# A change to a kernel

A Trainium2 kernel in Tile. Each change is traced through the code before it is run; then its result is given, and at the end why.

## The inputs

From the reference program:

~~~python
D_MODEL = 1024
BATCH = 1
SEQ = 1024
DEPTH = 1
CHUNK = 64
SGU_CHUNK = 128
SGU_WIDTH = D_MODEL // 2
SGU_GROUPS = 4
SGU_GROUP_DIM = SGU_WIDTH // SGU_GROUPS
MLSTM_WIDTH = D_MODEL // 2
MLSTM_HEADS = 4
MLSTM_V_DIM = MLSTM_WIDTH // MLSTM_HEADS
MLSTM_QK_DIM = MLSTM_V_DIM // 2
QK_TOTAL = MLSTM_HEADS * MLSTM_QK_DIM
CONV_WIDTH = 4
MIX_WIDTH = SGU_WIDTH + MLSTM_WIDTH
IN_WIDTH = 2 * SGU_WIDTH + 2 * QK_TOTAL + 2 * MLSTM_WIDTH + 2 * MLSTM_HEADS
D_FF = ((8 * D_MODEL // 3 + 127) // 128) * 128
EPS = 1e-6
kernel_name = "hybrid_sgu_mlstm_macaron_block"
_drawn_inputs = setup_inputs
def setup_inputs(seed: int = 0) -> dict:
    key = jax.random.key(seed)
    ks = jax.random.split(key, 24)
    def nrm(k, shape, scale):
        return jax.random.normal(k, shape, jnp.float32) * scale
    return {
        "x": nrm(ks[0], (BATCH, SEQ, D_MODEL), 1.0),
        "ffn1_norm": 1.0 + nrm(ks[1], (DEPTH, D_MODEL), 0.02),
        "ffn1_w_gate": nrm(ks[2], (DEPTH, D_MODEL, D_FF), D_MODEL ** -0.5),
        "ffn1_w_up": nrm(ks[3], (DEPTH, D_MODEL, D_FF), D_MODEL ** -0.5),
        "ffn1_w_down": nrm(ks[4], (DEPTH, D_FF, D_MODEL), D_FF ** -0.5),
        "mix_norm": 1.0 + nrm(ks[5], (DEPTH, D_MODEL), 0.02),
        "w_in": nrm(ks[6], (DEPTH, D_MODEL, IN_WIDTH), D_MODEL ** -0.5),
        "sgu_ln_g": 1.0 + nrm(ks[7], (DEPTH, SGU_WIDTH), 0.02),
        "sgu_ln_b": nrm(ks[8], (DEPTH, SGU_WIDTH), 0.02),
        "sgu_w": nrm(ks[9], (DEPTH, SGU_GROUPS, SGU_CHUNK, SGU_CHUNK), SGU_CHUNK ** -0.5),
        "sgu_b": 1.0 + nrm(ks[10], (DEPTH, SGU_GROUPS, SGU_CHUNK), 0.1),
        "conv_w": nrm(ks[11], (DEPTH, CONV_WIDTH, 2 * QK_TOTAL), CONV_WIDTH ** -0.5),
        "conv_b": nrm(ks[12], (DEPTH, 2 * QK_TOTAL), 0.02),
        "igate_b": nrm(ks[13], (DEPTH, MLSTM_HEADS), 0.1),
        "fgate_b": jnp.linspace(3.0, 6.0, MLSTM_HEADS, dtype=jnp.float32)[None, :]
                    + nrm(ks[14], (DEPTH, MLSTM_HEADS), 0.1),
        "mh_norm": 1.0 + nrm(ks[15], (DEPTH, MLSTM_WIDTH), 0.02),
        "w_out": nrm(ks[16], (DEPTH, MIX_WIDTH, D_MODEL), MIX_WIDTH ** -0.5),
        "ffn2_norm": 1.0 + nrm(ks[17], (DEPTH, D_MODEL), 0.02),
        "ffn2_w_gate": nrm(ks[18], (DEPTH, D_MODEL, D_FF), D_MODEL ** -0.5),
        "ffn2_w_up": nrm(ks[19], (DEPTH, D_MODEL, D_FF), D_MODEL ** -0.5),
        "ffn2_w_down": nrm(ks[20], (DEPTH, D_FF, D_MODEL), D_FF ** -0.5),
        "final_norm": 1.0 + nrm(ks[21], (D_MODEL,), 0.02),
    }
def setup_inputs(seed=0):
    import zlib
    import numpy as np
    out = dict(_drawn_inputs(seed))
    spreads = {}
    factors = {'ffn1_norm': 5.295,
     'mix_norm': 3.153,
     'sgu_ln_g': 89.904,
     'sgu_ln_b': 94.918,
     'conv_b': 37.14,
     'igate_b': 200.0,
     'mh_norm': 200.0,
     'ffn2_norm': 36.043,
     'final_norm': 20.845,
     'sgu_b': 14.236}
    for name, (base, spread) in spreads.items():
        noise = np.random.default_rng([zlib.crc32(name.encode()), seed]).standard_normal(out[name].shape)
        drawn = base * np.exp(spread * noise) if base else spread * noise
        out[name] = __import__('jax').numpy.asarray(drawn.astype(out[name].dtype))
    for name, factor in factors.items():
        out[name] = (out[name] * factor).astype(out[name].dtype)
    return out
~~~

## The kernel

This version passes the check below.

~~~python
from contextlib import ExitStack
import numpy as np
import concourse.bacc as bacc
import concourse.bass as bass
import concourse.tile as tile
from concourse import bass_utils, mybir
from concourse.masks import make_identity
F32 = mybir.dt.float32
F32R = mybir.dt.float32r
AF = mybir.ActivationFunctionType
ALU = mybir.AluOpType
PSUM = bass.MemoryType.PSUM
DRAM = bass.MemoryType.DRAM
P = 128
D = 1024
S = 1024
T = 512
NCH = S // T
KT = D // P
FF = 2816
NF = FF // P
NP = NF // 2
EPS = 1e-6
LNEXP = "natural_log_exp_and_others"
TABLES = {
    AF.Ln: LNEXP,
    AF.Exp: LNEXP,
    AF.Sqrt: "sqrt_and_others",
    AF.Silu: "silu_and_others",
    AF.Sigmoid: "sigmoid_and_others",
    AF.Gelu_apprx_tanh: "gelu_apprx_tanh_and_others",
}
NOSYNC = mybir.DependencyInfo(mybir.DependencyClass.NoSync, mybir.DependencyReason.DATA)
C_W = 32
C_B = 48
M_H = 52
G_B = 56
A_OF = {1: "A11", 2: "A12", 3: "S4", 4: "A22", 5: "S1", 6: "S2", 7: "S3"}
UNITS = ("A11", "A12", "A22", "S1", "S2", "S3", "S4")
GROUPS = ((0, 4), (4, 8), (8, 11))
STAGES = (5, 5, 7, 10, 12)
class Net:
    def __init__(self, ctx, tc, d):
        self.tc, self.nc, self.d = tc, tc.nc, d
        nc = self.nc
        def pool(name, bufs, **kw):
            return ctx.enter_context(tc.tile_pool(name=name, bufs=bufs, **kw))
        self.cp = pool("const", 1)
        self.big = pool("big", 14)
        self.xt = pool("xt", 17)
        self.st = pool("st", 3)
        self.pad = pool("pad", 1)
        self.dp = pool("dram", 1, space=DRAM)
        self.ones = self.cp.tile([P, P], F32R, name="ones")
        one = self.tmp("one", P)
        nc.vector.memset(one, 1.0)
        nc.vector.tensor_copy(self.ones, one)
        self.eps = self.cp.tile([P, 1], F32, name="eps")
        nc.vector.memset(self.eps, EPS)
        self.cols = self.cp.tile([P, d["cols"].shape[1]], F32, name="cols")
        nc.scalar.dma_start(self.cols, d["cols"])
        self.pad.tile([P, 48], F32, name="pad")
        self.ident = self.cp.tile([P, P], F32, name="ident")
        make_identity(nc, self.ident)
        self.mask = self.cp.tile([P, P], F32, name="mask")
        nc.gpsimd.memset(self.mask, 0.0)
        nc.gpsimd.affine_select(
            out=self.mask, in_=self.mask, compare_op=ALU.is_ge, fill=-1e30, base=0, pattern=[[1, P]], channel_multiplier=-1
        )
        self.loaded = None
        self.last_table = None
        self.turn = 0
        self.x = [[None] * KT for _ in range(NCH)]
    def ffn_pools(self, ctx):
        tc = self.tc
        self.rp = ctx.enter_context(tc.tile_pool(name="raw", bufs=5, reuse_waits="tile"))
        self.up = ctx.enter_context(tc.tile_pool(name="unit", bufs=4, reuse_waits="tile"))
        self.ps = ctx.enter_context(tc.tile_pool(name="ps", bufs=8, space=PSUM, reuse_waits="tile"))
    def mix_pools(self, ctx):
        tc = self.tc
        def pool(name, bufs, **kw):
            return ctx.enter_context(tc.tile_pool(name=name, bufs=bufs, reuse_waits="tile", **kw))
        self.rp = pool("mraw", 2)
        self.wp = pool("mw", 8)
        self.mp = pool("mix", 2)
        self.psg = pool("psg", 2, space=PSUM)
        self.psm = pool("psm", 3, space=PSUM)
        self.pss = pool("pss", 1, space=PSUM)
        self.wq = []
        self.wready = {}
        self.wcast, self.wsub = {}, {}
        self.wnext = 0
    def tmp(self, name, n=T):
        return self.xt.tile([P, T + 16], F32, tag="t", name=name)[:, 0:n]
    def after(self, ins, other):
        self.tc.add_manual_dep(ins.ins, other, NOSYNC, reason="not before its place")
    def table(self, out, in_, func, **kw):
        nc, tc = self.nc, self.tc
        name = TABLES[func]
        chain = []
        if name != self.loaded:
            self.loaded = name
            if name == LNEXP:
                chain.append(nc.scalar.preload_act_table_set(name))
        chain.append(nc.scalar.activation(out, in_, func, **kw))
        for ins in chain:
            if self.last_table is not None:
                tc.add_manual_dep(ins.ins, self.last_table, NOSYNC, reason="one table at a time")
            self.last_table = ins.ins.name
    def mm3(self, out, terms, start=True, stop=True):
        nc = self.nc
        n = len(terms)
        for i, (wh, wl, hh, hl) in enumerate(terms):
            nc.tensor.matmul(out, wh, hh, start=start and i == 0, stop=False, skip_group_check=True)
            nc.tensor.matmul(out, wh, hl, start=False, stop=False, skip_group_check=True)
            ins = nc.tensor.matmul(out, wl, hh, start=False, stop=stop and i == n - 1, skip_group_check=True)
        return ins
    def square(self, x, acc, pst, after=None):
        nc = self.nc
        if acc is None:
            acc = self.st.tile([P, T], F32, tag="s", name="acc")
            nc.scalar.activation(acc, x, AF.Square)
        else:
            sq = pst("sq")
            ins = nc.scalar.activation(sq, x, AF.Square)
            if after is not None:
                self.after(ins, after)
            nc.vector.tensor_add(acc, sq, acc)
        return acc
    def rstd(self, acc, hl, pst, pin=True):
        return self.rsqrt(self.total(self.hi_lo(acc, hl), pst, pin))
    def hi_lo(self, acc, hl):
        nc = self.nc
        hi, lo = hl[:, 0], hl[:, 1]
        nc.scalar.copy(hi, acc)
        nc.vector.tensor_sub(lo, acc, hi.bitcast(F32))
        return hi, lo
    def total(self, parts, pst, pin=True):
        nc = self.nc
        ps = pst("stat")
        for i, a in enumerate(parts):
            ins = nc.tensor.matmul(ps, self.ones, a, start=i == 0, stop=i == 1)
            if i == 0 and pin:
                self.tc.keep_in_program_order(ins)
        return ps
    def squares(self, c):
        nc = self.nc
        ps = self.fpsum("stat")
        for k in range(KT):
            if k % 4 == 0:
                sq = self.big.tile([P, 4, T], F32, tag="b", name="sq")
            nc.scalar.activation(sq[:, k % 4], self.x[c][k], AF.Square)
            if k % 2:
                pair = sq[:, k % 4 - 1]
                nc.vector.tensor_add(pair, pair, sq[:, k % 4])
                nc.tensor.matmul(ps, self.ones.bitcast(F32), pair, start=k == 1, stop=k == KT - 1)
        return ps
    def rsqrt(self, ps):
        nc = self.nc
        r = self.st.tile([P, T], F32, tag="s", name="rstd")
        q = self.st.tile([P, T], F32, tag="s", name="rsq")
        self.table(r, ps, AF.Ln, bias=self.eps, scale=1.0 / D)
        self.table(r, r, AF.Exp, scale=-0.5)
        nc.vector.tensor_mul(q, r, r)
        nc.vector.scalar_tensor_tensor(q, ps, D * EPS, q, op0=ALU.add, op1=ALU.mult)
        nc.vector.tensor_scalar(q, q, -0.5 / D, 1.5, op0=ALU.mult, op1=ALU.add)
        nc.vector.tensor_mul(r, r, q)
        return r
    def fpsum(self, name):
        return self.ps.tile([P, T], F32, tag="ps", name=name)
    def unit(self, name, tag=None):
        self.turn += 1
        return self.up.tile([P, 2, T], F32R, tag=tag or "uw"[self.turn % 2], name=name)
    def split(self, hi, lo, src, eng=None, after=None):
        nc = self.nc
        cast = nc.scalar.copy(hi, src)
        if after is not None:
            self.after(cast, after)
        (eng or nc.vector).tensor_sub(lo, src, hi.bitcast(F32))
        return cast.ins.name
    def load_x(self, src, k0=0, k1=KT, after=None):
        for c in range(NCH):
            for k in range(KT):
                t = self.tmp(f"x{c}{k}")
                ins = self.nc.sync.dma_start(t, src[c, :, k])
                if after is not None:
                    self.after(ins, after)
                self.x[c][k] = t
    def h_units(self, gcol, r):
        nc = self.nc
        self.h = {
            u: tuple(self.big.tile([P, 4, T], F32R, tag="b", name=f"{u}{s}") for s in ("h", "l")) for u in UNITS
        }
        def put(u, k, src, eng=None):
            self.split(self.h[u][0][:, k], self.h[u][1][:, k], src, eng)
        def norm(c, k):
            x = self.x[c][k]
            g = self.cols[:, gcol + k : gcol + k + 1]
            nc.vector.scalar_tensor_tensor(x, x, g, r[c], op0=ALU.mult, op1=ALU.mult)
            return x
        def first():
            for j, u in enumerate(("A11", "A12")):
                for k in range(4):
                    put(u, k, norm(0, 4 * j + k))
        def quads():
            x = self.x
            return [(x[0][k], x[0][4 + k], x[1][k], x[1][4 + k]) for k in range(4)]
        def s1():
            for k, (a11, a12, a21, a22) in enumerate(quads()):
                norm(1, k)
                norm(1, 4 + k)
                nc.vector.tensor_add(a21, a21, a22)
                put("S1", k, a21)
        def s2():
            for k, (a11, a12, a21, a22) in enumerate(quads()):
                nc.vector.tensor_sub(a21, a21, a11)
                put("S2", k, a21)
        def s4():
            for k, (a11, a12, a21, a22) in enumerate(quads()):
                nc.vector.tensor_sub(a12, a12, a21)
                put("S4", k, a12)
        def s3():
            for k, (a11, a12, a21, a22) in enumerate(quads()):
                nc.vector.tensor_sub(a21, a22, a21)
                put("S3", k, a21)
        def a22():
            for k, q in enumerate(quads()):
                put("A22", k, q[3])
        return first, (s1, s2, s4, s3, a22)
    def gate_up(self, n):
        nc, d = self.nc, self.d
        self.actd = {
            (u, g): self.dp.tile([q1 - q0, P, T], F32, name=f"act{n}{u}{g}")
            for u in UNITS
            for g, (q0, q1) in enumerate(GROUPS)
        }
        blocks = [(p, m) for p in range(NP) for m in ("g", "u")]
        rows, sil, fence, extra = {}, {}, {}, []
        early = 3
        def row(b, i):
            p, m = blocks[b]
            if (b, i) not in rows:
                if b == early - 1:
                    if not extra:
                        extra.append(self.big.tile([P, 4, T], F32, tag="b", name=f"r{m}"))
                    rows[b, i] = extra[0][:, 2 * i : 2 * i + 2]
                else:
                    rows[b, i] = self.rp.tile([P, 2, T], F32, tag="r", name=f"r{m}{i}")
                nc.sync.dma_start(rows[b, i].rearrange("p a t -> p (a t)"), d[f"{m}{n}"][2 * p + i])
            return rows[b, i]
        def weight(b, M):
            r0 = row(b, 0)
            if M in (1, 2):
                src = r0[:, M - 1]
            else:
                r1 = row(b, 1)
                if M == 5:
                    src = r1[:, 0]
                    nc.vector.tensor_sub(src, r1[:, 0], r0[:, 0])
                elif M == 6:
                    src = r1[:, 0]
                    nc.vector.tensor_sub(src, r1[:, 1], r1[:, 0])
                elif M == 7:
                    src = r0[:, 0]
                    nc.vector.tensor_sub(src, r1[:, 0], r0[:, 0])
                elif M == 4:
                    src = r0[:, 1]
                    nc.vector.tensor_sub(src, r0[:, 1], r1[:, 0])
                else:
                    src = r1[:, 1]
            w = self.unit("wu")
            name = self.split(w[:, 0], w[:, 1], src, after=fence.get("early"))
            if (b, M) == (early - 1, 2):
                fence["early"] = name
            return w
        bank, part = {}, {}
        place = {1: "X", 6: "X", 7: "X", 4: "X", 5: "Z", 3: "Z", 2: "W"}
        def product(b, M, w):
            ch = place[M]
            new = M in (1, 2, 5)
            if new:
                bank[b, ch] = self.fpsum("p" + ch)
            ps = bank[b, ch]
            hh, hl = self.h[A_OF[M]]
            ins = self.mm3(
                ps, [(w[:, 0, k * P : k * P + P], w[:, 1, k * P : k * P + P], hh[:, k], hl[:, k]) for k in range(4)], start=new
            )
            self.last_mm = ins.ins.name
            if (b, M) == (len(blocks) - 1, 1):
                self.gate = self.last_mm
        def evac(b, M):
            p, m = blocks[b]
            ps = bank[b, place[M]]
            key = {1: "m1", 5: "m5", 6: "u2"}.get(M)
            if key:
                part[b, key] = self.tmp(key)
                nc.scalar.copy(part[b, key], ps)
                return
            if M == 4:
                if m == "g":
                    s = self.tmp("s21")
                    self.table(s, ps, AF.Silu)
                    sil[p, "A21"] = s
                else:
                    s = sil[p, "A21"]
                    nc.vector.tensor_mul(s, ps, s)
                    finish(p)
                return
            key, name = {2: ("m1", "A11"), 3: ("u2", "A12"), 7: ("m5", "A22")}[M]
            t = part.pop((b, key))
            nc.vector.tensor_add(t, ps, t)
            if m == "g":
                self.table(t, t, AF.Silu)
                sil[p, name] = t
            else:
                s = sil[p, name]
                nc.vector.tensor_mul(s, t, s)
                store(p, name, s)
        def store(p, u, t):
            g = next(i for i, (q0, q1) in enumerate(GROUPS) if q0 <= p < q1)
            nc.sync.dma_start(self.actd[u, g][p - GROUPS[g][0]], t)
        def finish(p):
            a11, a12, a21, a22 = (sil.pop((p, q)) for q in ("A11", "A12", "A21", "A22"))
            s1 = a21
            nc.vector.tensor_add(s1, a21, a22)
            store(p, "S1", s1)
            s2, s3, s4 = (self.tmp(q) for q in ("S2", "S3", "S4"))
            nc.vector.tensor_sub(s2, s1, a11)
            store(p, "S2", s2)
            nc.vector.tensor_sub(s3, a22, s2)
            store(p, "S3", s3)
            nc.vector.tensor_sub(s4, a12, s2)
            store(p, "S4", s4)
        steps = [(b, M) for M in (1, 2) for b in range(early)]
        steps += [(b, M) for M in (5, 6, 3, 7, 4) for b in range(early)][:-1]
        for b in range(early, len(blocks)):
            steps += [(b, 1), (b - 1, 4)] + [(b, M) for M in (2, 5, 6, 3, 7)]
        steps.append((len(blocks) - 1, 4))
        return steps, weight, product, evac
    def run(self, steps, weight, product, evac, ahead, hold=0, stages=(), at=(), early=()):
        held = []
        ready = {}
        n = len(steps)
        for what, lead in early:
            for i in range(min(lead, n)):
                what(*steps[i])
        for i in range(min(ahead, n)):
            ready[i] = weight(*steps[i])
        for i, (b, M) in enumerate(steps):
            for what, lead in early:
                if i + lead < n:
                    what(*steps[i + lead])
            product(b, M, ready.pop(i))
            if i < hold:
                held.append((b, M))
            else:
                evac(b, M)
            if i + ahead < len(steps):
                ready[i + ahead] = weight(*steps[i + ahead])
            for when, what in stages:
                if when == i:
                    what()
            if i == hold:
                for step in held:
                    evac(*step)
            for when, what in at:
                if when == (b, M):
                    what()
    def down(self, n, xsrc, hook, order, early=None):
        nc, d = self.nc, self.d
        gate = self.gate
        quad, strm, bank = {}, {}, {}
        def part(p, i, j):
            if p not in quad:
                quad[p] = (self.big.tile([P, 4, T], F32, tag="b", name="wq"), set())
            t, have = quad[p]
            q = 2 * i + j
            if q not in have:
                have.add(q)
                ins = nc.sync.dma_start(t[:, q], d[f"d{n}"][2 * p + i, :, j * T : j * T + T])
                self.after(ins, gate)
            return t[:, q]
        def stream(M, p):
            u = A_OF[M]
            g = next(i for i, (q0, q1) in enumerate(GROUPS) if q0 <= p < q1)
            q0, q1 = GROUPS[g]
            if (u, g) not in strm:
                strm[u, g] = self.big.tile([P, 4, T], F32, tag="b", name="as")
            t = strm[u, g][:, p - q0]
            if (u, "p", p) not in strm:
                strm[u, "p", p] = t
                ins = nc.sync.dma_start(t, self.actd[u, g][p - q0])
                self.after(ins, gate)
            return t
        source = {1: (0, 0), 2: (1, 0), 5: (0, 1), 6: (0, 1), 7: (0, 0), 4: (1, 0), 3: (1, 1)}
        def fetch(M, p):
            stream(M, p)
            part(p, *source[M])
            if M == 6:
                part(p, 1, 1)
        def diff(M, p):
            src = part(p, *source[M])
            if M == 5:
                nc.vector.tensor_sub(src, src, part(p, 0, 0))
            elif M == 6:
                nc.vector.tensor_sub(src, part(p, 1, 1), src)
            elif M == 7:
                nc.vector.tensor_sub(src, part(p, 0, 1), src)
            elif M == 4:
                nc.vector.tensor_sub(src, src, part(p, 0, 1))
        def units(M, p):
            a = self.unit("au", "u")
            self.split(a[:, 0], a[:, 1], stream(M, p))
            w = self.unit("wu", "w")
            self.split(w[:, 0], w[:, 1], part(p, *source[M]))
            return a, w
        place = {1: "X", 6: "X", 7: "X", 4: "X", 5: "Z", 3: "Z", 2: "W"}
        adds = {1: (0, 0), 2: (0, 0), 5: (1, 4), 6: (0, 4), 3: (0, 4), 7: (1, 4), 4: (1, 0)}
        left = {(c, k): 0 for c in range(NCH) for k in range(KT)}
        for M in order:
            c, k0 = adds[M]
            for j in range(4):
                left[c, k0 + j] += 1
        def product(M, p, aw):
            a, w = aw
            ch = place[M]
            new = p == 0 and M in (1, 2, 5)
            for j in range(4):
                if new:
                    bank[ch, j] = self.fpsum("p" + ch)
                s = slice(j * P, j * P + P)
                ins = self.mm3(bank[ch, j], [(w[:, 0, s], w[:, 1, s], a[:, 0], a[:, 1])], start=new, stop=p == NP - 1)
            self.last_mm = ins.ins.name
        def evac(M, p):
            if p < NP - 1:
                return
            c, k0 = adds[M]
            self.evacs = []
            for j in range(4):
                x = self.x[c][k0 + j]
                ins = nc.vector.scalar_tensor_tensor(x, bank[place[M], j], 0.5, x, op0=ALU.mult, op1=ALU.add)
                self.evacs.append(ins)
                left[c, k0 + j] -= 1
                if left[c, k0 + j] == 0:
                    hook(c, k0 + j)
        steps = [(M, p) for M in order for p in range(NP)]
        hooks = [((order[0], 3), lambda: self.load_x(xsrc, after=self.last_mm))]
        if early:
            hooks.append(early)
        self.run(steps, units, product, evac, ahead=3, at=hooks, early=((fetch, 8), (diff, 5)))
    def plan(self, key, src):
        self.wq.append((key, src))
    def prepare(self, upto):
        nc = self.nc
        while self.wnext < min(upto, len(self.wq)):
            key, src = self.wq[self.wnext]
            self.wnext += 1
            raw = self.rp.tile([P, 1024], F32, tag="mr", name="raw")
            nc.sync.dma_start(raw, src)
            hi = self.wp.tile([P, 1024], F32R, tag="w", name="whi")
            if key == "gates":
                h3, r3 = (t.rearrange("p (k m) -> p k m", m=P) for t in (hi, raw))
                nc.scalar.copy(h3[:, :, 0:64], r3[:, :, 0:64])
                nc.vector.tensor_sub(h3[:, :, 64:P], r3[:, :, 64:P], h3[:, :, 0:64].bitcast(F32))
                self.wready[key] = hi
                continue
            lo = self.wp.tile([P, 1024], F32R, tag="w", name="wlo")
            cast = nc.scalar.copy(hi, raw)
            self.wcast[key] = cast.ins.name
            self.wsub[key] = nc.vector.tensor_sub(lo, raw, hi.bitcast(F32)).ins.name
            self.wready[key] = (hi, lo)
    def weight(self, key, ahead):
        at = next(i for i, (k, _) in enumerate(self.wq) if k == key)
        self.prepare(at + 1 + ahead)
        return self.wready[key]
    def norm(self, c, gcol, r, after=None):
        nc = self.nc
        hi = [self.big.tile([P, 4, T], F32R, tag="b", name=f"hh{c}{j}") for j in range(2)]
        lo = [self.big.tile([P, 4, T], F32R, tag="b", name=f"hl{c}{j}") for j in range(2)]
        for k in range(KT):
            h = self.tmp("hn")
            g = self.cols[:, gcol + k : gcol + k + 1]
            nc.vector.scalar_tensor_tensor(h, self.x[c][k], g, r, op0=ALU.mult, op1=ALU.mult)
            a, b = hi[k // 4][:, k % 4], lo[k // 4][:, k % 4]
            cast = nc.scalar.copy(a, h)
            if after is not None:
                self.after(cast, after)
            nc.vector.tensor_sub(b, h, a.bitcast(F32))
        return [(hi[k // 4][:, k % 4], lo[k // 4][:, k % 4]) for k in range(KT)]
    def plan_mix(self):
        d = self.d
        for key in ("qk0", "qk1", "gates", "qk2", "qk3"):
            self.plan(key, d["wg"] if key == "gates" else d["wqk"][int(key[2])])
        for key, n in (("u", 4), ("v", 4), ("o", 4), ("r", 4), ("w", 8)):
            for i in range(n):
                self.plan(f"{key}{i}", d["w" + key][i])
    def block(self, key, c, h, middle=None):
        wh, wl = self.weight(key, 2)
        self.turn += 1
        if key[0] in "uq" and self.turn % 2:
            ps = self.psm.tile([P, T], F32, tag="po", name="pb")
        else:
            ps = self.psg.tile([P, T], F32, tag="pg", name="pg")
        terms = [(wh[:, k * P : k * P + P], wl[:, k * P : k * P + P], *h[c][k]) for k in range(KT)]
        self.mm3(ps, terms[:4], stop=False)
        if middle:
            middle()
        ins = self.mm3(ps, terms[4:], start=False)
        self.log.append(ins.ins.name)
        return ps
    def tokens(self, key, n, h):
        nc = self.nc
        w = [self.weight(f"{key}{i}", 1) for i in range(4)]
        ps = self.psg.tile([P, T], F32, tag="pg", name="pt")
        c, t0 = n // 4, (n % 4) * P
        for k in range(KT):
            wh, wl = (a[:, (k % 2) * T : (k % 2) * T + T] for a in w[k // 2])
            hh, hl = (a[:, t0 : t0 + P] for a in h[c][k])
            nc.tensor.matmul(ps, hh, wh, start=k == 0, stop=False)
            nc.tensor.matmul(ps, hh, wl, start=False, stop=False)
            nc.tensor.matmul(ps, hl, wh, start=False, stop=k == KT - 1)
        return ps
    def rows(self, name):
        return self.big.tile([P, 4, T], F32, tag="b", name=name).rearrange("p (b a) t -> p b (a t)", b=2)
    def gate_rows(self):
        nc = self.nc
        t = self.rows("Rf")
        self.R, self.f = t[:, 0], t[0:4, 1]
        nc.gpsimd.memset(self.R[0:64], 0.0)
    def gate_block(self, c, h):
        nc = self.nc
        gb = self.cols[:, G_B : G_B + 2]
        w = self.weight("gates", 2)
        ps = self.psg.tile([P, T], F32, tag="pg", name="pgate")
        for k in range(KT):
            wk = w[:, k * P : k * P + P]
            nc.tensor.matmul(ps, wk, h[c][k][0], start=k == 0, stop=False)
            nc.tensor.matmul(ps, wk, h[c][k][1], start=False, stop=k == KT - 1)
        cs = slice(c * T, c * T + T)
        def evac():
            for j, row in ((0, self.R[0:4, cs]), (1, self.f[:, cs])):
                nc.vector.tensor_scalar_add(row, ps[32 * j : 32 * j + 4], gb[0:4, j : j + 1])
                nc.vector.tensor_add(row, row, ps[64 + 32 * j : 68 + 32 * j])
        return evac
    def gate_math(self):
        nc = self.nc
        R, f = self.R, self.f
        ig = R[0:4]
        ew, lk = self.rows("ew"), self.rows("lk")
        e, w, l, keep = ew[0:4, 0], ew[0:4, 1], lk[0:4, 0], lk[0:4, 1]
        nc.gpsimd.memset(keep, 1.0)
        nc.gpsimd.memset(keep.rearrange("p (n t) -> p n t", t=P)[:, :, 0:1], 0.0)
        nc.scalar.activation(e, f, AF.Abs)
        self.table(e, e, AF.Exp, scale=-1.0)
        nc.vector.tensor_scalar_add(w, e, 1.0)
        self.table(l, w, AF.Ln)
        nc.vector.scalar_tensor_tensor(e, w, -1.0, e, op0=ALU.add, op1=ALU.subtract)
        self.table(w, l, AF.Exp, scale=-1.0)
        nc.vector.tensor_mul(e, e, w)
        nc.vector.tensor_sub(l, l, e)
        nc.vector.scalar_tensor_tensor(f, f, 0.0, l, op0=ALU.min, op1=ALU.subtract)
        b, m = e, w
        nc.vector.tensor_tensor_scan(b, keep, f, 0.0, op0=ALU.mult, op1=ALU.add)
        nc.vector.tensor_tensor_scan(m, f, ig, 0.0, op0=ALU.add, op1=ALU.max)
        nc.vector.tensor_sub(ig, ig, b)
        nc.vector.tensor_sub(f, b, m)
        nc.gpsimd.tensor_scalar_max(R[32:36], m, -88.0)
        self.table(R[32:36], R[32:36], AF.Exp, scale=-1.0)
        m3, f3, l3 = (t.rearrange("p (n t) -> p n t", t=P) for t in (m, f, l))
        mp = self.cp.tile([P, 8, 1], F32, name="mp")[0:4]
        nc.vector.memset(mp[:, 0:1], 0.0)
        nc.vector.tensor_copy(mp[:, 1:8], m3[:, 0:7, P - 1 : P])
        nc.vector.tensor_add(l3, f3, mp.to_broadcast([4, 8, P]))
        self.table(l, l, AF.Exp)
        self.scr = self.dp.tile([2, 4, S], F32, name="scr")
        nc.scalar.dma_start(self.scr[0], f)
        nc.scalar.dma_start(self.scr[1], l)
    def mix(self, h, x1, stats, rest, tail, nstats, nrest):
        nc, d = self.nc, self.d
        self.log = []
        self.gate_rows()
        qkt = [self.rows(f"qk{c}") for c in range(2)]
        qk = [qkt[j // 2][:, j % 2] for j in range(4)]
        halo = [self.mp.tile([P, 3], F32, tag=f"halo{j}", name=f"halo{j}", bufs=1) for j in range(4)]
        def qk_block(j, c, middle=None):
            cw = self.cols[:, C_W + 4 * j : C_W + 4 * j + 4]
            cb = self.cols[:, C_B + j : C_B + j + 1]
            ps = self.block(f"qk{j}", c, h, middle)
            oc = qk[j][:, c * T : c * T + T]
            raw = self.tmp("qkraw", T + 3)
            nc.scalar.copy(raw[:, 3 : T + 3], ps)
            nc.scalar.activation(oc, ps, AF.Identity, bias=cb, scale=cw[:, 3:4])
            if c == 0:
                nc.gpsimd.memset(raw[:, 0:3], 0.0)
                nc.gpsimd.tensor_copy(halo[j], raw[:, T : T + 3])
            else:
                nc.gpsimd.tensor_copy(raw[:, 0:3], halo[j])
            def conv():
                for i in (2, 1, 0):
                    nc.vector.scalar_tensor_tensor(
                        oc, raw[:, i : i + T], cw[:, i : i + 1], oc, op0=ALU.mult, op1=ALU.add
                    )
            return conv
        conv = [qk_block(0, 0), qk_block(1, 0, stats)]
        rest()
        gate = self.gate_block(0, h)
        conv.append(qk_block(2, 0))
        gate()
        for f in conv:
            f()
        conv = [qk_block(0, 1), qk_block(1, 1)]
        gate = self.gate_block(1, h)
        gate()
        self.gate_math()
        for f in conv:
            f()
        qk_block(2, 1)()
        for c in range(NCH):
            qk_block(3, c)()
        u = [self.big.tile([P, 4, T], F32, tag="b", name=f"u{c}") for c in range(NCH)]
        def u_block(j):
            for c in range(NCH):
                ps = self.block(f"u{j}", c, h)
                self.table(u[c][:, j], ps, AF.Gelu_apprx_tanh)
        for j in range(3):
            u_block(j)
        pr = self.psm.tile([P, 8, 36], F32, tag="po", name="rT")
        for n in range(8):
            nc.tensor.transpose(pr[:, n], self.R[0:36, n * P : n * P + P], self.ident[0:36, 0:36])
        rT = self.mp.tile([P, 8, 36], F32, tag="rT", name="rTs", bufs=1)
        nc.vector.tensor_copy(rT, pr)
        u_block(3)
        lnp = [self.tmp(f"lnp{i}") for i in range(2)]
        sgp = [self.tmp(f"sgp{i}").rearrange("p (g t) -> p g t", g=4) for i in range(2)]
        for i in range(2):
            nc.scalar.dma_start(lnp[i], d["ln"][i].partition_broadcast(P))
        nc.scalar.dma_start(sgp[0], d["sgw"])
        nc.scalar.dma_start(sgp[1], d["sgb"].partition_broadcast(P))
        nc.gpsimd.memset(sgp[0][64:128, :, 0:64], 0.0)
        v = []
        mv = self.mp.tile([P, 8, 2], F32, tag="mv", name="mv", bufs=1)
        for n in range(8):
            ps = self.tokens("v", n, h)
            vt = self.tmp("v")
            v.append(vt)
            self.table(vt, ps, AF.Gelu_apprx_tanh)
            st = self.mp.tile([P, 6], F32, tag="bn", name="bn")
            nc.vector.bn_stats(st, vt)
            nc.vector.bn_aggr(mv[:, n], st)
        for j in range(4):
            self.table(qk[j], qk[j], AF.Silu)
            if j >= 2:
                nc.vector.tensor_scalar_mul(qk[j], qk[j], 0.125)
        o0 = self.block("o0", 0, h)
        o1 = self.block("o0", 1, h)
        rs = self.mp.tile([P, 8, 1], F32, tag="rs", name="rs", bufs=1)
        self.table(rs, mv[:, :, 1:2], AF.Sqrt, bias=self.eps)
        nc.vector.reciprocal(rs, rs)
        for n in range(8):
            c, i = n // 4, n % 4
            vt = v[n]
            nc.vector.scalar_tensor_tensor(vt, vt, mv[:, n, 0:1], lnp[0], op0=ALU.subtract, op1=ALU.mult)
            nc.vector.scalar_tensor_tensor(vt, vt, rs[:, n], lnp[1], op0=ALU.mult, op1=ALU.add)
            po = self.psm.tile([P, 4, P], F32, tag="po", name="sgu")
            for g in range(4):
                nc.tensor.matmul(po[:, g], vt[:, g * P : g * P + P], sgp[0][:, g], start=True, stop=True)
            y = self.tmp("sy").rearrange("p (g t) -> p g t", g=4)
            nc.vector.tensor_add(y, po, sgp[1])
            uv = u[c][:, :, i * P : i * P + P]
            nc.gpsimd.tensor_mul(uv, uv, y)
        so = [self.big.tile([P, 4, T], F32, tag="b", name=f"so{c}") for c in range(NCH)]
        for j in range(4):
            for c in range(NCH):
                ps = (o0, o1)[c] if j == 0 else self.block(f"o{j}", c, h)
                self.table(so[c][:, j], ps, AF.Sigmoid)
        abc = [[self.tmp(f"abc{b}{c}") for c in range(NCH)] for b in range(2)]
        for b in range(2):
            for c in range(NCH):
                for hh in range(2):
                    src = self.scr[1, 2 * b + hh, c * T : c * T + T]
                    nc.sync.dma_start(abc[b][c][64 * hh : 64 * hh + 64], src.partition_broadcast(64))
        st = {}
        C = [None] * 9
        def part_a(n):
            s = st[n] = {}
            tk = slice(n * P, n * P + P)
            c, tc = n // 4, slice((n % 4) * P, (n % 4) * P + P)
            nb = self.st.tile([P, 4, P], F32, tag="s", name="nb")
            nc.sync.dma_start(nb, self.scr[0, :, tk].partition_broadcast(P))
            ps = self.tokens("r", n, h)
            va = s["va"] = self.mp.tile([P, 4, P + 1], F32, tag="va", name="va")
            nc.gpsimd.memset(va[:, :, P : P + 1], 1.0)
            nc.scalar.copy(va[:, :, 0:P], ps.rearrange("p (h v) -> p h v", v=P))
            pst = [self.psg.tile([P, 2, P], F32, tag="pu", name=f"pst{i}") for i in range(2)]
            for hd in range(4):
                r = slice(64 * (hd % 2), 64 * (hd % 2) + 64)
                ins = nc.tensor.matmul(
                    pst[hd % 2][:, hd // 2], qk[2 + hd // 2][r, tk], qk[hd // 2][r, tk], start=True, stop=True
                )
                if hd == 0:
                    self.tc.keep_in_program_order(ins)
            E = self.tmp("E").rearrange("p (g t) -> p g t", g=4)
            for hd in range(4):
                nc.vector.scalar_tensor_tensor(
                    E[:, hd], nb[:, hd], rT[:, n, hd : hd + 1], self.mask, op0=ALU.add, op1=ALU.min
                )
            self.table(E, E, AF.Exp)
            W = s["W"] = self.tmp("W").rearrange("p (g t) -> p g t", g=4)
            W2, E2 = (t.rearrange("p (b i) t -> p i b t", i=2) for t in (W, E))
            for i in range(2):
                nc.vector.tensor_mul(W2[:, i], E2[:, i], pst[i])
            if n < 7:
                pk = self.psm.tile([P, 2, P], F32, tag="po", name="pk")
                for b in range(2):
                    nc.tensor.transpose(pk[:, b], qk[2 + b][:, tk], self.ident)
                kE = s["kE"] = self.mp.tile([P, 4, 64], F32, tag="kE", name="kE")
                nc.vector.tensor_mul(
                    kE, pk.rearrange("p b (h e) -> p (b h) e", e=64), E[:, :, P - 1 : P].to_broadcast([P, 4, 64])
                )
            if n > 0:
                qa = s["qa"] = self.mp.tile([P, 2, P], F32, tag="qa", name="qa")
                for b in range(2):
                    nc.gpsimd.tensor_mul(qa[:, b], qk[b][:, tk], abc[b][c][:, tc])
        def part_b(n):
            s = st[n]
            va, W = s["va"], s["W"]
            pn = [self.psm.tile([P, 2, P + 1], F32, tag="po", name="pn") for _ in range(2)]
            for hd in range(4):
                o = pn[hd % 2][:, hd // 2]
                nc.tensor.matmul(o, W[:, hd], va[:, hd], start=True, stop=n == 0)
                if n > 0:
                    r = slice(64 * (hd % 2), 64 * (hd % 2) + 64)
                    nc.tensor.matmul(o, s["qa"][r, hd // 2], C[n][r, hd // 2], start=False, stop=True)
            if n < 7:
                pc = self.psm.tile([P, 2, P + 1], F32, tag="po", name="pc")
                C[n + 1] = self.mp.tile([P, 2, P + 1], F32, tag="C", name="C")
                for hd in range(4):
                    r = slice(64 * (hd % 2), 64 * (hd % 2) + 64)
                    nc.tensor.matmul(pc[r, hd // 2], s["kE"][:, hd], va[:, hd], start=True, stop=True)
                if n == 0:
                    nc.vector.tensor_copy(C[1], pc)
                else:
                    e = (n % 4) * P + P - 1
                    for b in range(2):
                        nc.vector.scalar_tensor_tensor(
                            C[n + 1][:, b], C[n][:, b], abc[b][n // 4][:, e : e + 1], pc[:, b], op0=ALU.mult, op1=ALU.add
                        )
            dn = self.mp.tile([P, 4, 1], F32, tag="dn", name="dn")
            dn2 = dn.rearrange("p (b i) o -> p i b o", i=2)
            for i in range(2):
                nc.scalar.activation(dn2[:, i], pn[i][:, :, P : P + 1], AF.Abs)
            nc.vector.tensor_max(dn, dn, rT[:, n, 32:36].unsqueeze(2))
            nc.vector.reciprocal(dn, dn)
            hh = s["hh"] = self.tmp("hh").rearrange("p (g t) -> p g t", g=4)
            hh2 = hh.rearrange("p (b i) v -> p i b v", i=2)
            for i in range(2):
                nc.vector.tensor_mul(hh2[:, i], pn[i][:, :, 0:P], dn2[:, i].to_broadcast([P, 2, P]))
            sq = self.tmp("hsq").rearrange("p (g t) -> p g t", g=4)
            nc.scalar.activation(sq, hh, AF.Square)
            ss = self.mp.tile([P, 4, 1], F32, tag="ss", name="ss")
            nc.vector.tensor_reduce(ss, sq, axis=mybir.AxisListType.X, op=ALU.add)
            self.table(ss, ss, AF.Ln, bias=self.eps, scale=1.0 / P)
            self.table(ss, ss, AF.Exp, scale=-0.5)
            nc.gpsimd.tensor_mul(hh, hh, ss.to_broadcast([P, 4, P]))
        def part_c(n):
            s = st.pop(n)
            c, t0 = n // 4, (n % 4) * P
            py = self.pss.tile([P, 4, P], F32, tag="st", name="py")
            for hd in range(4):
                nc.tensor.transpose(py[:, hd], s["hh"][:, hd], self.ident)
            for hd in range(4):
                y = so[c][:, hd, t0 : t0 + P]
                mh = self.cols[:, M_H + hd : M_H + hd + 1]
                nc.vector.scalar_tensor_tensor(y, py[:, hd], mh, y, op0=ALU.mult, op1=ALU.mult)
        yh = [None, None]
        def split(c):
            out = []
            for j in range(2):
                hi = self.big.tile([P, 4, T], F32R, tag="b", name=f"yh{c}{j}")
                lo = self.big.tile([P, 4, T], F32R, tag="b", name=f"yl{c}{j}")
                for k in range(4):
                    src = u[c][:, k] if j == 0 else so[c][:, k]
                    nc.scalar.copy(hi[:, k], src)
                    nc.gpsimd.tensor_sub(lo[:, k], src, hi[:, k].bitcast(F32))
                    out.append((hi[:, k], lo[:, k]))
            yh[c] = out
        def w_out(ds, c):
            for k in ds:
                xt = self.tmp("x2")
                ins = nc.sync.dma_start(xt, x1[c, :, k])
                self.after(ins, self.log[-2])
                self.x[c][k] = xt
                ps = self.block(f"w{k}", c, yh)
                nc.vector.tensor_add(xt, ps, xt)
                tail(c, k)
        part_a(0)
        for n in range(7):
            part_a(n + 1)
            part_b(n)
            if n > 0:
                part_c(n - 1)
            if n == 5:
                split(0)
        w_out(range(0, 1), 0)
        part_b(7)
        part_c(6)
        w_out(range(1, 3), 0)
        part_c(7)
        split(1)
        w_out(range(3, 4), 0)
        w_out(range(0, 4), 1)
        w_out(range(4, 8), 0)
        w_out(range(4, 5), 1)
        nstats(0)
        w_out(range(5, 6), 1)
        nrest(0)
        w_out(range(6, 8), 1)
def layer(ctx, tc, d):
    net = Net(ctx, tc, d)
    nc = tc.nc
    r = [None, None]
    def mixst(name):
        return net.pss.tile([P, T], F32, tag="st", name=name)
    def mixsq(name):
        return net.psg.tile([P, T], F32, tag="pu", name=name)
    def mixhl():
        return net.wp.tile([P, 2, T], F32R, tag="w", name="sp")
    order = (2, 1, 5, 6, 3, 7, 4)
    x1 = net.dp.tile([NCH, P, KT, T], F32, name="x1")
    x2 = net.dp.tile([NCH, P, KT, T], F32, name="x2")
    with ExitStack() as f1:
        net.ffn_pools(f1)
        net.load_x(d["x"])
        r[0] = net.rsqrt(net.squares(0))
        ps = net.squares(1)
        first, kinds = net.h_units(0, r)
        first()
        r[1] = net.rsqrt(ps)
        net.run(*net.gate_up(1), ahead=6, hold=6, stages=list(zip(STAGES, kinds)))
        accs = [None, None]
        count = [0, 0]
        h = [None, None]
        pending = []
        def tail(c, k):
            if c and k < 4:
                pending.append(k)
                return
            finish(c, k)
        def finish(c, k):
            ins = nc.scalar.dma_start(x1[c, :, k], net.x[c][k])
            after = net.wcast["qk0"] if c and k < 4 else None
            if after:
                net.after(ins, after)
            accs[c] = net.square(net.x[c][k], accs[c], net.tmp, after)
            count[c] += 1
            if c == 0 and count[c] == KT:
                r[0] = net.rstd(accs[0], net.unit("sp"), net.fpsum)
        def early():
            h[0] = net.norm(0, 8, r[0], net.last_mm)
        net.down(1, d["x"], tail, order, ((4, 5), early))
    with ExitStack() as m:
        net.mix_pools(m)
        net.plan_mix()
        net.prepare(2)
        for ins in net.evacs:
            net.after(ins, net.wsub["qk0"])
        for k in pending:
            finish(1, k)
        def stats1():
            r[1] = net.rstd(accs[1], mixhl(), mixst)
        def rest1():
            h[1] = net.norm(1, 8, r[1])
        accs2 = [None, None]
        def tail2(c, k):
            nc.scalar.dma_start(x2[c, :, k], net.x[c][k])
            accs2[c] = net.square(net.x[c][k], accs2[c], mixsq)
        r2 = [None, None]
        h2 = []
        def nstats(c):
            r2[c] = net.rstd(accs2[c], mixhl(), mixst)
        def nrest(c):
            h2.extend(net.h_units(16, r2))
            h2[0]()
        net.mix(h, x1, stats1, rest1, tail2, nstats, nrest)
    with ExitStack() as f2:
        net.ffn_pools(f2)
        sums = net.hi_lo(accs2[1], net.unit("sp"))
        def stats2():
            r2[1] = net.rsqrt(net.total(sums, net.fpsum, False))
        stages = [(1, stats2)] + list(zip(STAGES, h2[1]))
        net.run(*net.gate_up(2), ahead=6, hold=6, stages=stages)
        accs3 = [None, None]
        count3 = [0, 0]
        last = {}
        def output(c, ps):
            rf = net.rsqrt(ps)
            for j in range(KT):
                o = net.x[c][j]
                nc.vector.scalar_tensor_tensor(o, o, net.cols[:, 24 + j : 25 + j], rf, op0=ALU.mult, op1=ALU.mult)
                (nc.sync if j % 2 else nc.scalar).dma_start(d["out"][c, :, j], o)
        def tail3(c, k):
            x = net.x[c][k]
            count3[c] += 1
            if c == 0 or k >= 4:
                accs3[c] = net.square(x, accs3[c], net.tmp)
                if count3[c] == KT:
                    output(c, net.total(net.hi_lo(accs3[c], net.unit("sp")), net.fpsum))
                return
            ones = net.ones.bitcast(F32)
            if count3[c] == 5:
                last["ps"] = net.fpsum("stat")
                nc.tensor.matmul(last["ps"], ones, accs3[c], start=True, stop=False)
            sq = net.unit("sq").bitcast(F32)[:, 0]
            nc.scalar.activation(sq, x, AF.Square)
            nc.tensor.matmul(last["ps"], ones, sq, start=False, stop=count3[c] == KT)
            if count3[c] == KT:
                output(c, last["ps"])
        net.down(2, x2, tail3, order)
def blocks(w):
    n = w.shape[1] // P
    return np.ascontiguousarray(w.reshape(KT, P, n, P).transpose(2, 1, 0, 3)).reshape(n, P, D)
def pairs(w):
    return np.ascontiguousarray(w.reshape(4, 2, P, T).transpose(0, 2, 1, 3)).reshape(4, P, D)
def kernel(**inputs):
    a = {k: np.asarray(v) for k, v in inputs.items()}
    arr = {}
    arr["x"] = np.ascontiguousarray(a["x"][0].reshape(NCH, T, KT, P).transpose(0, 3, 2, 1))
    cols = [a[k].reshape(KT, P).T for k in ("ffn1_norm", "mix_norm", "ffn2_norm", "final_norm")]
    cols.append(a["conv_w"][0].reshape(4, 4, P).transpose(2, 1, 0).reshape(P, 16))
    cols.append(a["conv_b"].reshape(4, P).T)
    cols.append(a["mh_norm"].reshape(4, P).T)
    gb = np.zeros((P, 2), np.float32)
    gb[0:4, 0] = a["igate_b"][0]
    gb[0:4, 1] = a["fgate_b"][0]
    cols.append(gb)
    arr["cols"] = np.ascontiguousarray(np.concatenate(cols, axis=1))
    for n in (1, 2):
        arr[f"g{n}"] = blocks(a[f"ffn{n}_w_gate"][0])
        arr[f"u{n}"] = blocks(a[f"ffn{n}_w_up"][0])
        arr[f"d{n}"] = np.ascontiguousarray(a[f"ffn{n}_w_down"][0].reshape(NF, P, D))
    w = a["w_in"][0]
    arr["wu"] = blocks(w[:, 0:512])
    arr["wv"] = pairs(w[:, 512:1024])
    arr["wqk"] = blocks(w[:, 1024:1536])
    arr["wr"] = pairs(w[:, 1536:2048])
    arr["wo"] = blocks(w[:, 2048:2560])
    wg = np.zeros((D, P), np.float32)
    for i in (0, 64):
        wg[:, i : i + 4] = w[:, 2560:2564]
        wg[:, i + 32 : i + 36] = w[:, 2564:2568]
    arr["wg"] = blocks(wg)[0]
    arr["ww"] = blocks(a["w_out"][0])
    arr["ln"] = np.ascontiguousarray(np.stack([a["sgu_ln_g"][0], a["sgu_ln_b"][0]]))
    arr["sgw"] = np.ascontiguousarray(a["sgu_w"][0].transpose(2, 0, 1))
    arr["sgb"] = np.ascontiguousarray(a["sgu_b"][0])
    nc = bacc.Bacc("TRN2", target_bir_lowering=False, num_devices=1)
    d = {k: nc.dram_tensor(k, list(v.shape), F32, kind="ExternalInput").ap() for k, v in arr.items()}
    d["out"] = nc.dram_tensor("out", [NCH, P, KT, T], F32, kind="ExternalOutput").ap()
    with ExitStack() as ctx:
        tc = ctx.enter_context(tile.TileContext(nc))
        layer(ctx, tc, d)
    res = bass_utils.run_bass_kernel_spmd(nc, [arr], core_ids=[0])
    out = np.asarray(res.results[0]["out"])
    return np.ascontiguousarray(out.transpose(0, 3, 2, 1).reshape(1, S, D))
~~~

## The check

Each version is built for the chip and then run in the instruction-level simulator with its race detector on. The run must end, and the outputs must be finite and agree with the reference within bounds. A version can fail by a data race, a semaphore race, a deadlock, NaN or inf, wrong values, a read of memory that it has not written, or a refusal by the build. The simulator fills memory that was never written with NaN and refuses most reads of bytes that still belong to an earlier tile. Tile gives a tile its slot at its first write; tiles of one tag take their slots in the order in which the code first writes them, while other ready work may be reordered; a deadlock over slots is found when the kernel is built.

## Change 1, to the kernel above

~~~diff
--- before.py
+++ after.py
@@ -38,7 +38,7 @@
 A_OF = {1: "A11", 2: "A12", 3: "S4", 4: "A22", 5: "S1", 6: "S2", 7: "S3"}
 UNITS = ("A11", "A12", "A22", "S1", "S2", "S3", "S4")
 GROUPS = ((0, 4), (4, 8), (8, 11))
-STAGES = (5, 5, 7, 10, 12)
+STAGES = (5, 6, 9, 12, 14)
 class Net:
     def __init__(self, ctx, tc, d):
         self.tc, self.nc, self.d = tc, tc.nc, d
@@ -235,7 +235,7 @@
             for g, (q0, q1) in enumerate(GROUPS)
         }
         blocks = [(p, m) for p in range(NP) for m in ("g", "u")]
-        rows, sil, fence, extra = {}, {}, {}, []
+        rows, sil, fence, extra, first = {}, {}, {}, [], []
         early = 3
         def row(b, i):
             p, m = blocks[b]
@@ -270,7 +270,7 @@
                     src = r1[:, 1]
             w = self.unit("wu")
             name = self.split(w[:, 0], w[:, 1], src, after=fence.get("early"))
-            if (b, M) == (early - 1, 2):
+            if (b, M) == (early, 2):
                 fence["early"] = name
             return w
         bank, part = {}, {}
@@ -293,7 +293,12 @@
             ps = bank[b, place[M]]
             key = {1: "m1", 5: "m5", 6: "u2"}.get(M)
             if key:
-                part[b, key] = self.tmp(key)
+                if M == 1 and b <= early:
+                    if not first:
+                        first.append(self.big.tile([P, 4, T], F32, tag="b", name="m"))
+                    part[b, key] = first[0][:, b]
+                else:
+                    part[b, key] = self.tmp(key)
                 nc.scalar.copy(part[b, key], ps)
                 return
             if M == 4:
@@ -307,8 +312,10 @@
                     finish(p)
                 return
             key, name = {2: ("m1", "A11"), 3: ("u2", "A12"), 7: ("m5", "A22")}[M]
-            t = part.pop((b, key))
-            nc.vector.tensor_add(t, ps, t)
+            t = src = part.pop((b, key))
+            if M == 2 and b <= early:
+                t = self.tmp("m1")
+            nc.vector.tensor_add(t, ps, src)
             if m == "g":
                 self.table(t, t, AF.Silu)
                 sil[p, name] = t
@@ -331,10 +338,11 @@
             store(p, "S3", s3)
             nc.vector.tensor_sub(s4, a12, s2)
             store(p, "S4", s4)
-        steps = [(b, M) for M in (1, 2) for b in range(early)]
+        steps = [(b, M) for M in (1, 2) for b in range(early)] + [(early, 1), (early, 2)]
         steps += [(b, M) for M in (5, 6, 3, 7, 4) for b in range(early)][:-1]
         for b in range(early, len(blocks)):
-            steps += [(b, 1), (b - 1, 4)] + [(b, M) for M in (2, 5, 6, 3, 7)]
+            steps += ([] if b == early else [(b, 1)]) + [(b - 1, 4)]
+            steps += [(b, M) for M in ((5, 6, 3, 7) if b == early else (2, 5, 6, 3, 7))]
         steps.append((len(blocks) - 1, 4))
         return steps, weight, product, evac
     def run(self, steps, weight, product, evac, ahead, hold=0, stages=(), at=(), early=()):
@@ -836,7 +844,7 @@
         first, kinds = net.h_units(0, r)
         first()
         r[1] = net.rsqrt(ps)
-        net.run(*net.gate_up(1), ahead=6, hold=6, stages=list(zip(STAGES, kinds)))
+        net.run(*net.gate_up(1), ahead=6, hold=0, stages=list(zip(STAGES, kinds)))
         accs = [None, None]
         count = [0, 0]
         h = [None, None]
@@ -888,7 +896,7 @@
         def stats2():
             r2[1] = net.rsqrt(net.total(sums, net.fpsum, False))
         stages = [(1, stats2)] + list(zip(STAGES, h2[1]))
-        net.run(*net.gate_up(2), ahead=6, hold=6, stages=stages)
+        net.run(*net.gate_up(2), ahead=6, hold=0, stages=stages)
         accs3 = [None, None]
         count3 = [0, 0]
         last = {}
~~~

### Trace

1. Hunks in order.
- `STAGES` becomes (5, 6, 9, 12, 14): the points where s1, s2, s4, s3 and a22 are emitted. They touch the x tiles (`xt`, tag "t", 17 slots) and the unit tiles (`big`, tag "b", 14 slots).
- A new list `first` in `gate_up`.
- The fence key moves from (2, 2) to (3, 2): NoSync edges on weight casts.
- `evac` for M=1, b<=3 writes `first[0][:, b]`, a new "b" tile [P, 4, T], instead of a "t" tile.
- `evac` for M=2, b<=3 writes a fresh "t" tile and reads `src` from the "b" tile.
- `steps`: (3,1) and (3,2) move forward, and the b=3 round loses them.
- Both `run` calls use `hold=0`.

2. Step list by hand. 0-2 are (0..2,1), 3-5 are (0..2,2), 6 is (3,1), 7 is (3,2), 8-10 are M=5, 11-13 M=6, 14-16 M=3, 17-19 M=7, 20 is (0,4), 21 is (1,4); `[:-1]` drops (2,4). Round b=3 then gives (2,4) at 22 and (3,5), (3,6), (3,3), (3,7) at 23-26. Round b=4 gives (4,1), (3,4), (4,2) and so on. Is a pair lost or doubled? (3,1) and (3,2) occur once, (2,4) returns at 22, and (3,4) at 28. The last, (21,4), is appended as before. Each pair occurs once.

3. Are units written before they are read, in code order? `A_OF` gives M=5 S1, M=6 S2, M=3 S4, M=7 S3, M=4 A22. S1 is emitted after step 5 and read at 8; S2 after 6, read at 11; S4 after 9, read at 14; S3 after 12, read at 17; A22 after 14, read at 20. Steps 0-7 read only A11 and A12, which `first()` writes before. In FFN2 `stats2` runs at step 1, ahead of s1, which needs `r[1]`. Closed.

4. `hold=0`: `if i < hold` is never true, so `held` stays empty and each `evac` follows its product. At i=0 the loop over `held` runs over nothing.

5. "t" slots. The 16 x tiles leave one free slot. In step 3, `t = self.tmp("m1")` for b=0 takes it, and it lives as `sil[0,"A11"]` until `finish(0)`. In step 4 the tile for b=1 has no slot. What frees one? The last read of `x[0][0..3]` is `nc.vector.tensor_sub(a21, a21, a11)` in s2, coded after step 6, which is later in code. Is there a cycle? s2 needs s1, `r[1]` and the S1 put, none of which takes a "t" tile or needs evac(1,2). The blocked add waits while other ready work goes on. Four slots come free.

6. Demand after that: evac(1,2), (2,2), (3,2) take three, two of which return after their stores; (2,2) stays as `sil[1,"A11"]`. M=5 at 8-10 takes three `m5`. Long-lived now: 2+3 = 5, exactly 1+4. M=6 takes three `u2`, covered by the four a12 tiles freed by s4, which needs no `u2`. s3 frees four a21 more. Before A22 the highest is 8 simultaneous, under 13. At 20-21, six tiles are live before `s21` plus S2, S3, S4: ten against 13. Closed.

7. "b" slots, in first-write order: A11 (2), A12 (2), `extra`, `m`, S1, S2, S4, S3 (8) make 14. A22h and A22l are the 15th and 16th, so both `m` and `extra` must be released. `m` is last read at evac(3,2), step 7, with no need of A22. `extra` is last read in weight(2,4), index 22: `tensor_sub(src, r0[:, 1], r1[:, 0])` and its split. That weight is issued after product 16, which is after a22 in code. Does it wait on A22? Units alternate two tags of 4 slots, so index 22 reuses index 14's slot, released by product (0,3) reading S4. Products 0-19 never read A22. No cycle. The earlier `sq` tiles are free by then. In FFN2, `yh` holds 8 slots and A11/A12 4, so `extra` and `m` fill 14, and S1 waits for the mixer's last w_out products, which depend on nothing here.

8. PSUM, tag "ps", 8 banks. FFN1: stat0, stat1, X0, X1, X2, W0, W1, W2 fill all. X3 takes a stat bank after `rsqrt`, W3 the other. Z0 then waits for a W bank: W0 returns at evac(0,2), which has the free "t" slot. Z1 and Z2 wait for W1, W2 or W3, which wait on s2 only; s2 needs no bank beyond stat1. In FFN2 the order is X0, X1, stat, X2, W0, W1, W2, X3; W3 can take stat's bank, released by `rsqrt`; the matmuls into stat read `sums`, ready without W3. X0 returns at 20, before X4 at 27. Closed.

9. Accumulation: M=6 adds onto X after M=1 with `start=False`. Its matmul overwrites what `nc.scalar.copy(part[b, key], ps)` reads, so the tracked write-after-read holds it. Each X, W or Z tile sits in its own bank and opens with `start=True`, so the zero-region clear that the Trainium skill's PSUM page describes reaches no other group. (3,1) moved early has its own bank too.

10. Row tiles, pool "raw", 5 slots. Order now: (0,0), (1,0), (3,0), (0,1), (1,1); block 2 uses `extra`. That is five. The sixth, (3,1), is requested with weight 23 after product 17. It needs row 0's release, which weight(0,4), index 20, gives; that unit takes the slot of product 12. Closed. In block 3 the weight order 1, 2, 5, 6, 3, 7, 4 is unchanged, so the in-place differences keep their meaning.

11. Fence: casts for indices 8 on follow cast 7. Cast 7 needs a unit slot: in FFN1 indices 0-7 fill eight. In FFN2 the `sp` unit holds one, and index 7 takes its slot after `total`, emitted at step 1, or index 1's slot after product 1. Neither `total` nor its stat bank needs a later cast. No cycle.

12. New operands. `first[0][:, b]` has b from 0 to 3 in [P, 4, T], each [128, 512] float32, matching `ps`. ScalarE writes each section before DVE reads it, under `part[b,"m1"]`. `tensor_add(t, ps, src)` has one PSUM input and one SBUF input, within the skill's limit of one tensor input from PSUM. For M=3 and M=7, `t` is `src`, as before.

13. Silu chain: Silu of (0,2) follows the second rsqrt's tables, coded earlier in both FFNs. `sil[1,"A11"]` is set at step 5 and read at step 7. The chain never places s1 or s2's plain copies behind a Silu, so evac(1,2)'s slot still comes free.

14. Weighing: arithmetic is unchanged and every write precedes its read. The riskiest accesses are the "t" tile of evac(1,2), freed by s2's `tensor_sub(a21, a21, a11)`, and A22l, freed by weight(2,4), which needs only product 14. Neither wait closes a cycle. The forecast is a pass, with the remaining doubt on slot scheduling.

Verdict before the run: it passes the check (chance of passing: 85 in 100).

### Result

The version passed the check. It also gave the right result on a Trainium2 chip.

## Why change 1 passed

A near version deadlocked:

~~~text
DeadlockException: Deadlock detected!
Tile A22l_186 (needed by I-611, InstTensorTensor from kernel.py::179) is waiting for a slot of tag 'b' of pool 'big' (bufs=14); all of that tag's slots are held by A11h_181, A11l_182, A12h_183, A12l_184, A22h_185, S1h_187, S1l_188, S2h_189, S2l_190, S3h_191, S3l_192, S4h_193, S4l_194, m_285.
Tile wu_811 (needed by I-812, InstTensorCopy from kernel.py::176) is waiting for a slot of tag 'w' of pool 'unit' (bufs=4); all of that tag's slots are held by wu_607, wu_652, wu_726, wu_773.
[cut]
~~~

From that version to this one:

~~~diff
--- before.py
+++ after.py
@@ -313,6 +313,8 @@
                 return
             key, name = {2: ("m1", "A11"), 3: ("u2", "A12"), 7: ("m5", "A22")}[M]
-            t = part.pop((b, key))
-            nc.vector.tensor_add(t, ps, t)
+            t = src = part.pop((b, key))
+            if M == 2 and b <= early:
+                t = self.tmp("m1")
+            nc.vector.tensor_add(t, ps, src)
             if m == "g":
                 self.table(t, t, AF.Silu)
~~~

The tightest place is tag "b" of `big`: A11 and A12 (4 tiles), the extra row tile, `m`, and S1, S2, S4, S3 (8) make 14, so A22h and A22l need two releases before any M=4 product can read them.

The lines `t = src = part.pop((b, key))`, `t = self.tmp("m1")` and `nc.vector.tensor_add(t, ps, src)` make evac(3,2), index 7, the last reader of `m`, which needs no A22. The extra row is last read by weight(2,4), which is coded after a22 but also needs no A22.

In the near version `nc.vector.tensor_add(t, ps, t)` wrote back into `m`, and `sil[p, name] = t` kept its sections as `sil[0,"A11"]` and `sil[1,"A11"]`. They are last read by `nc.vector.tensor_sub(s2, s1, a11)` in `finish`, where `s1` needs the M=4 product, which reads A22. The message shows this: A22l waits while `m_285` is among the 14 holders; the extra row is gone and A22h is in. The wait on `wu_811` is likely a consequence, as stalled products hold their weight units.

The rule, from the code and the message: a tile must be released without needing a tile that waits for its slot. The version also ran correctly on a Trainium2 chip.

The trace in hindsight. The forecast was right. Step 7 decided it: 4 + 2 + 8 = 14 slots, with `m` last read at evac(3,2). It did not mention that the separate result tile is what ends `m` there; step 5 covered that tile's slots.

Step 6, "two of which return after their stores", is false: the `m1` tiles of blocks 1 and 3 return after `tensor_mul(s, t, s)`; the stores read `s`.

Step 14, "needs only product 14", is false: weight(2,4) also needs `r1[:, 0]` as weight(2,6) left it, and its in-place write of `r0[:, 1]` must follow the reads of weight(2,2).

Step 7, "`yh` holds 8 slots and A11/A12 4", is false for FFN2: the first write of A11 needs `r2[0]`, which needs every `w_out` product of c=0, so the four tiles of `yh[0]` are released by then. S1 does wait for the last products, but through `r2[1]`.

The passing build settles the doubt on slot scheduling.

To carry over. When an intermediate moves into a tile of a full tag, check whether an in-place result stays there as a long-lived value, and whether its last reader needs a tile waiting for that same slot.
